# Prologue of the hybrid layer: memory value projection split by contraction rows instead of output columns, with the load, rounding and transpose order rearranged around it

A Trainium2 kernel in raw Bass, reviewed for correctness before it was run.

## The reference

~~~python
import jax, jax.numpy as jnp
from jax import lax
import numpy as np
D_MODEL = 1024
BATCH = 1
SEQ = 512
DEPTH = 1
MEM_LEN = 256
CONV_WIDTH = 512
CONV_K = 3
HG_HEADS = 4
HG_F = 128
HG_I = 128
HG_QK = HG_HEADS * HG_F
HG_WIDTH = HG_HEADS * HG_I
HG_CHUNK = 32
MEM_HEADS = 4
MEM_HEAD_DIM = 128
MEM_WIDTH = MEM_HEADS * MEM_HEAD_DIM
N_BRANCH = 3
BRANCH_WIDTH = 512
D_FF = 4 * D_MODEL
ALPHA = (2.0 * DEPTH) ** 0.25
BETA = (8.0 * DEPTH) ** -0.25
LN_EPS = 1e-5
RMS_EPS = 1e-6
IN_SPLITS = (CONV_WIDTH, CONV_WIDTH, CONV_WIDTH, HG_QK, HG_QK, HG_WIDTH, HG_WIDTH, MEM_WIDTH, D_MODEL, D_MODEL, D_MODEL)
IN_COLS = sum(IN_SPLITS)
kernel_name = "hybrid_conv_hgrn2_memattn_postnorm"
def _layer_norm(x, g, b):
    xf = x.astype(jnp.float32)
    mu = jnp.mean(xf, axis=-1, keepdims=True)
    var = jnp.mean(jnp.square(xf - mu), axis=-1, keepdims=True)
    y = (xf - mu) * lax.rsqrt(var + LN_EPS) * g.astype(jnp.float32) + b.astype(jnp.float32)
    return y.astype(x.dtype)
def _short_conv_mixer(gate_b, gate_c, h, conv_w):
    u = gate_c * h
    seq = u.shape[1]
    u_pad = jnp.pad(u, ((0, 0), (CONV_K - 1, 0), (0, 0)))
    y = u_pad[:, 0:seq] * conv_w[0]
    for tap in range(1, CONV_K):
        y = y + u_pad[:, tap:tap + seq] * conv_w[tap]
    return gate_b * y
def _hgrn2_mixer(q, f_logit, i, g, lb, norm_w):
    bsz, seq, _ = q.shape
    n_chunk = seq // HG_CHUNK
    f32 = jnp.float32
    fl = f_logit.astype(f32)
    lb = lb.astype(f32)
    sig = jax.nn.sigmoid(fl)
    log_f = jnp.log(lb + (1.0 - lb) * sig)
    k = (1.0 - lb) * jax.nn.sigmoid(-fl)
    def to_chunks(t, d):
        return t.reshape(bsz, n_chunk, HG_CHUNK, HG_HEADS, d).transpose(0, 3, 1, 2, 4)
    qc = to_chunks(jax.nn.silu(q.astype(f32)), HG_F)
    kc = to_chunks(k, HG_F)
    vc = to_chunks(i.astype(f32), HG_I)
    bc = jnp.cumsum(to_chunks(log_f, HG_F), axis=3)
    b_ref = bc[:, :, :, HG_CHUNK // 2 - 1:HG_CHUNK // 2, :]
    b_last = bc[:, :, :, -1:, :]
    causal = jnp.tril(jnp.ones((HG_CHUNK, HG_CHUNK), dtype=bool))
    scores = jnp.einsum('bhntf,bhnsf->bhnts', qc * jnp.exp(bc - b_ref), kc * jnp.exp(b_ref - bc))
    scores = jnp.where(causal, scores, 0.0)
    o_intra = jnp.einsum('bhnts,bhnsv->bhntv', scores, vc)
    q_in = qc * jnp.exp(bc)
    k_out = kc * jnp.exp(b_last - bc)
    decay = jnp.exp(b_last[:, :, :, 0, :])
    def step(state, xs):
        q_n, k_n, v_n, dec_n = xs
        o_n = jnp.einsum('bhtf,bhfv->bhtv', q_n, state)
        state = dec_n[..., None] * state + jnp.einsum('bhsf,bhsv->bhfv', k_n, v_n)
        return state, o_n
    xs = (jnp.moveaxis(q_in, 2, 0), jnp.moveaxis(k_out, 2, 0), jnp.moveaxis(vc, 2, 0), jnp.moveaxis(decay, 2, 0))
    init = jnp.zeros((bsz, HG_HEADS, HG_F, HG_I), f32)
    _, o_inter = lax.scan(step, init, xs)
    o = o_intra + jnp.moveaxis(o_inter, 0, 2)
    o = o.transpose(0, 2, 3, 1, 4).reshape(bsz, seq, HG_HEADS, HG_I)
    o = o * lax.rsqrt(jnp.mean(o * o, axis=-1, keepdims=True) + RMS_EPS) * norm_w.astype(f32)
    o = o.reshape(bsz, seq, HG_WIDTH) * jax.nn.silu(g.astype(f32))
    return o.astype(q.dtype)
def _memory_attention(q, mem_k, mem_v):
    bsz, seq, _ = q.shape
    qh = q.reshape(bsz, seq, MEM_HEADS, MEM_HEAD_DIM)
    kh = mem_k.reshape(bsz, MEM_LEN, MEM_HEADS, MEM_HEAD_DIM)
    vh = mem_v.reshape(bsz, MEM_LEN, MEM_HEADS, MEM_HEAD_DIM)
    s = jnp.einsum('bthd,bmhd->bhtm', qh, kh).astype(jnp.float32) * (MEM_HEAD_DIM ** -0.5)
    p = jax.nn.softmax(s, axis=-1).astype(vh.dtype)
    o = jnp.einsum('bhtm,bmhd->bthd', p, vh)
    return o.reshape(bsz, seq, MEM_WIDTH)
def _hybrid_layer(x, mem, lb, w_in, conv_w, hg_norm_w, w_mem_k, w_mem_v, w_branch, b_gate, w_o,
                  ln1_g, ln1_b, w_up, w_down, ln2_g, ln2_b):
    bsz, seq, _ = x.shape
    proj = jnp.einsum('bsd,dc->bsc', x, w_in)
    split_idx = [int(v) for v in np.cumsum(IN_SPLITS)[:-1]]
    cb, cc, ch, hq, hf, hi, hg, mq, ga, gb, gc = jnp.split(proj, split_idx, axis=-1)
    y_a = _short_conv_mixer(cb, cc, ch, conv_w)
    y_b = _hgrn2_mixer(hq, hf, hi, hg, lb, hg_norm_w)
    y_c = _memory_attention(mq, jnp.einsum('bmd,dw->bmw', mem, w_mem_k), jnp.einsum('bmd,dw->bmw', mem, w_mem_v))
    b_ga, b_gb, b_gc = jnp.split(b_gate, N_BRANCH, axis=-1)
    merged = (jax.nn.sigmoid(ga + b_ga) * jnp.einsum('bsw,wd->bsd', y_a, w_branch[0])
              + jax.nn.sigmoid(gb + b_gb) * jnp.einsum('bsw,wd->bsd', y_b, w_branch[1])
              + jax.nn.sigmoid(gc + b_gc) * jnp.einsum('bsw,wd->bsd', y_c, w_branch[2]))
    mixed = jnp.einsum('bsd,de->bse', merged, w_o)
    x = _layer_norm(ALPHA * x + mixed, ln1_g, ln1_b)
    h = jnp.square(jax.nn.relu(jnp.einsum('bsd,df->bsf', x, w_up)))
    x = _layer_norm(ALPHA * x + jnp.einsum('bsf,fd->bsd', h, w_down), ln2_g, ln2_b)
    return x
def setup_inputs(seed: int = 0) -> dict:
    key = jax.random.key(seed)
    ks = jax.random.split(key, 20)
    nrm = jax.random.normal
    f32 = jnp.float32
    return {
        'x': nrm(ks[0], (BATCH, SEQ, D_MODEL), f32),
        'mem': nrm(ks[1], (BATCH, MEM_LEN, D_MODEL), f32),
        'lower_bounds': 0.02 * nrm(ks[2], (DEPTH, HG_QK), f32),
        'w_in': nrm(ks[3], (DEPTH, D_MODEL, IN_COLS), f32) * D_MODEL ** -0.5,
        'conv_w': nrm(ks[4], (DEPTH, CONV_K, CONV_WIDTH), f32) * CONV_K ** -0.5,
        'hg_norm_w': 1.0 + 0.02 * nrm(ks[5], (DEPTH, HG_I), f32),
        'w_mem_k': nrm(ks[6], (DEPTH, D_MODEL, MEM_WIDTH), f32) * D_MODEL ** -0.5,
        'w_mem_v': nrm(ks[7], (DEPTH, D_MODEL, MEM_WIDTH), f32) * (D_MODEL ** -0.5 * BETA),
        'w_branch': nrm(ks[8], (DEPTH, N_BRANCH, BRANCH_WIDTH, D_MODEL), f32) * (BRANCH_WIDTH ** -0.5 * BETA),
        'b_gate': 0.02 * nrm(ks[9], (DEPTH, N_BRANCH * D_MODEL), f32),
        'w_o': nrm(ks[10], (DEPTH, D_MODEL, D_MODEL), f32) * (D_MODEL ** -0.5 * BETA),
        'ln1_g': 1.0 + 0.02 * nrm(ks[11], (DEPTH, D_MODEL), f32),
        'ln1_b': 0.02 * nrm(ks[12], (DEPTH, D_MODEL), f32),
        'w_up': nrm(ks[13], (DEPTH, D_MODEL, D_FF), f32) * (D_MODEL ** -0.5 * BETA),
        'w_down': nrm(ks[14], (DEPTH, D_FF, D_MODEL), f32) * (D_FF ** -0.5 * BETA),
        'ln2_g': 1.0 + 0.02 * nrm(ks[15], (DEPTH, D_MODEL), f32),
        'ln2_b': 0.02 * nrm(ks[16], (DEPTH, D_MODEL), f32),
    }
def reference(x, mem, lower_bounds, w_in, conv_w, hg_norm_w, w_mem_k, w_mem_v, w_branch, b_gate, w_o,
              ln1_g, ln1_b, w_up, w_down, ln2_g, ln2_b):
    lb_soft = jax.nn.softmax(lower_bounds.astype(jnp.float32), axis=0)
    lb_all = jnp.cumsum(lb_soft, axis=0) - lb_soft[0:1]
    for layer in range(DEPTH):
        x = _hybrid_layer(x, mem, lb_all[layer], w_in[layer], conv_w[layer], hg_norm_w[layer],
                          w_mem_k[layer], w_mem_v[layer], w_branch[layer], b_gate[layer], w_o[layer],
                          ln1_g[layer], ln1_b[layer], w_up[layer], w_down[layer], ln2_g[layer], ln2_b[layer])
    return x
_drawn_inputs = setup_inputs
def setup_inputs(seed=0):
    import zlib
    import numpy as np
    out = dict(_drawn_inputs(seed))
    spreads = {}
    factors = {'mem': 6.068,
     'hg_norm_w': 64.0,
     'w_mem_k': 6.932,
     'w_mem_v': 5.81,
     'b_gate': 8.0,
     'ln1_g': 7.595,
     'ln1_b': 7.854,
     'ln2_g': 8.165,
     'ln2_b': 8.173}
    for name, (base, spread) in spreads.items():
        noise = np.random.default_rng([zlib.crc32(name.encode()), seed]).standard_normal(out[name].shape)
        drawn = base * np.exp(spread * noise) if base else spread * noise
        out[name] = __import__('jax').numpy.asarray(drawn.astype(out[name].dtype))
    for name, factor in factors.items():
        out[name] = (out[name] * factor).astype(out[name].dtype)
    return out
~~~

## The kernel before

This version passed the check below.

Parts that the change does not touch are left out, as marked.

~~~python
from contextlib import ExitStack
import concourse.bass as bass
from concourse import mybir
F32 = mybir.dt.float32
F32R = mybir.dt.float32r
U32 = mybir.dt.uint32
ALU = mybir.AluOpType
ACT = mybir.ActivationFunctionType
AX_X = mybir.AxisListType.X
P = 128
T = 512
D = 1024
KD = D // P
M = 256
WID = 512
HEADS = WID // P
TB = T // P
C = 32
NCH = T // C
QD = P // C
DFF = 4 * D
DEPTH = 1
ALPHA = (2.0 * DEPTH) ** 0.25
LN_EPS = 1e-5
RMS_EPS = 1e-6
SCALE = float(P) ** -0.5
SLAB = 2048
MAIN = 4
COL = dict(cb=0, cc=WID, ch=2 * WID, q=3 * WID, f=4 * WID, v=5 * WID, g=6 * WID, mq=7 * WID, gate=8 * WID)
PROJ = ["mq", "f", "q", "v", "g", "cc", "ch", "cb"]
S_PROJ, N_PROJ = 4, len(PROJ)
S_GATE, N_GATE = S_PROJ + 2 * N_PROJ, 6
S_OUT = S_GATE + 3 * N_GATE
S_MLP, N_MLP = S_OUT + 4, 11
G_MLP = DFF // D
M_PROJ, M_GATE = 8, 8 + 2 * 16
M_OUT = M_GATE + 3 * 16
M_MLP = M_OUT + 8
AUX_PRO = [("t%d" % i, 4 + i % 4) for i in range(13)]
AUX_HALF = ([("as%d" % b, 4 + b) for b in range(4)] + [("pt%d" % b, 4 + b) for b in range(4)]
            + [("pv0", 4), ("pv1", 5), ("sc0", 4), ("sc1", 5), ("ko0", 6), ("ko1", 7), ("kv0", 6), ("kv1", 7)]
            + [("out0", 4), ("out1", 5), ("ms0", 6), ("ms1", 7)])
AUX_LN = [("x%d%d" % (b, j), 4 + 2 * (b % 2) + j) for b in range(TB) for j in range(2)]
PRODUCTS = ("m1", "m5", "m6", "m3", "m2", "m7", "m4")
FORM_OF = dict(m1=0, m2=1, m5=2, m7=3, m6=4, m3=5, m4=0)
FORMS = 6
UP_SLABS = 4
PAIRS = 4
DOWN_BANK = dict(m1=4, m6=4, m7=4, m4=4, m5=6, m3=6, m2=0)
DOWN_OPENS = ("m1", "m5", "m2")
LAST_READ = dict(m6="m1", m7="m6", m4="m7", m3="m5")
SHARED = ((2, 0), (2, 1), (3, 0), (0, 0))
LAST_BLOCKS = (2, 3, 0)
LAST_FOUR = (("m7", 0), ("m4", 0), ("m7", 1), ("m4", 1))
# ... lines 55 to 79 left out
PRO = Aux(AUX_PRO, [])
HALF = Aux(AUX_HALF, [(AUX_PRO, 1)])
LNT = Aux(AUX_LN, [(AUX_PRO, 1), (AUX_HALF, 2)])
def build(nc, x, mem, lower_bounds, w_in, conv_w, hg_norm_w, w_mem_k, w_mem_v, w_branch, b_gate, w_o,
          ln1_g, ln1_b, w_up, w_down, ln2_g, ln2_b, out):
    ds = bass.ds
    with ExitStack() as ctx:
        def sb(name, shape, dt=F32):
            return ctx.enter_context(nc.sbuf_tensor(name, shape, dt))
        def sem(name):
            return ctx.enter_context(nc.semaphore(name))
# ... lines 91 to 102 left out
        PT_ROW = (6, 7, 10, 11)
# ... lines 104 to 142 left out
        h_kept = small[:, 8192:9216].rearrange("p (j t) -> p j t", j=PAIRS)
        form_hi, form_lo = (y.rearrange("p (f a) t -> p f (a t)", f=FORMS) for y in (y_hi, y_lo))
        ident = sb("ident", [P, P])
        ones = sb("ones", [P, P], F32R)
        scan_keep = sb("scan_keep", [P, T], mybir.dt.uint8)
        causal = sb("causal", [P, P], U32)
        par = sb("par", [P, 41])
        CONV_W, LB, NORM_W = 24, 36, 40
        lbw = sb("lbw", [P, 6, HEADS])
        eps = sb("eps", [P, 2])
        smx = sb("smx", [P, 4, TB, 2])
        decay = sb("decay", [P, 2 * TB, QD])
        decays = sb("decays", [P, 2 * TB, QD + 1])
        stats = sb("stats", [P, 2, 6])
        mv = sb("mv", [P, 2])
        lnw = sb("lnw", [P, 2])
        last_norm = lbw[:, 0:3, :]
        bank = [ctx.enter_context(nc.psum_tensor("bank%d" % n, [P, T], F32))[:, :] for n in range(8)]
        small_landed = sem("small_landed")
        mem_landed = [sem("mem_landed%d" % j) for j in range(4)]
        front_landed = [sem("front_landed%d" % j) for j in range(6)]
        value_landed = [sem("value_landed0"), sem("value_landed1")]
        x_landed = [sem("x_landed0"), sem("x_landed1")]
        slab_landed = [sem("slab_landed0"), sem("slab_landed1")]
        x_again = sem("x_again")
        ln_landed = sem("ln_landed")
        stored = sem("stored")
        slab_hi = sem("slab_hi")
        slab_lo = sem("slab_lo")
        tile_done = sem("tile_done")
        main_read = [sem("main_read%d" % n) for n in range(MAIN)]
        aux_done = sem("aux_done")
        aux_read = {b: sem("aux_read%d" % b) for b in range(4, 8)}
        names = """ident_ready consts_ready lb_diff lb_exp lb_ready transposed_hi negmax_ready probs_ready vhalf_ready
            logf_ready diffs_ready exps_ready sig_q operands attn_hi khalf_ready half_hi qm_rounded pt_rounded sq_split sig_g
            conv_hi sq_ready rstd_ready hgrn_ready hgrn_hi branch_split merge_done merged_hi
            merged_split var_ready std_ready x1_ready x1_hi resid_ready
            y_ready dve_chain pool_chain state_step conv_tapped ln_step front_hi front_lo""".split()
        (ident_ready, consts_ready, lb_diff, lb_exp, lb_ready, transposed_hi, negmax_ready, probs_ready, vhalf_ready,
         logf_ready, diffs_ready, exps_ready, sig_q, operands, attn_hi, khalf_ready, half_hi, qm_rounded, pt_rounded, sq_split, sig_g,
         conv_hi, sq_ready, rstd_ready, hgrn_ready, hgrn_hi, branch_split, merge_done, merged_hi,
         merged_split, var_ready, std_ready, x1_ready, x1_hi, resid_ready,
         y_ready, dve_chain, pool_chain, state_step, conv_tapped, ln_step, front_hi, front_lo) = (sem(n) for n in names)
# ... lines 186 to 195 left out
        OPERANDS = 10
# ... lines 197 to 200 left out
        OUT_ROUND = 22
        def mlp_round(g):
            return g * 4 + 24
        def main_of(eng, rnd, t):
            eng.wait_ge(tile_done, rnd * MAIN + (t + 1))
            return bank[t % MAIN]
        def main_copied(eng, rnd, t):
            eng.wait_ge(main_read[t % MAIN], rnd + (t // MAIN + 1))
        def aux_of(eng, phase, name, it=0):
            eng.wait_ge(aux_done, phase.done(name, it))
# ... lines 211 to 230 left out
        def _(sp):
            def load(s, r, src, k):
                if not isinstance(s, int) or s >= 2:
                    sp.wait_ge(slab_lo, s - 1)
                if len(src.shape) == 4:
                    src = src.rearrange("p k n c -> p k (n c)")
                sp.dma_start(raw[:, r, :].rearrange("p (k c) -> p k c", k=k), src).then_inc(slab_landed[r], 16)
            for j in range(4):
                part = slice(j * 256, (j + 1) * 256)
                sp.dma_start(mem_tok[:, :, part], mem[0].rearrange("(b p) d -> p b d", p=P)[:, :, part])\
                    .then_inc(mem_landed[j], 16)
                part = slice(2 * j, 2 * j + 2)
                sp.dma_start(raw[:, 0, :].rearrange("p (k c) -> p k c", k=KD)[:, part], wmk[:, part, 0:256])\
                    .then_inc(front_landed[j], 16)
            for e in range(2):
                part = slice(e * KD // 2, (e + 1) * KD // 2)
                sp.dma_start(raw[:, 1, :].rearrange("p (k c) -> p k c", k=KD)[:, part], wmk[:, part, 256:512])\
                    .then_inc(front_landed[4 + e], 16)
            def x_load(e):
                part = slice(e * WID, (e + 1) * WID)
                sp.dma_start(x_tok[:, :, part], x_t[:, :, part]).then_inc(x_landed[e], 16)
            for e in range(2):
                x_load(e)
                sp.dma_start(raw_v[:, e].rearrange("p (k c) -> p k c", k=KD), wmv[:, :, e * 256:(e + 1) * 256])\
                    .then_inc(value_landed[e], 16)
            for to, rows_of in ((par_rows[0:24], b_gate[0].rearrange("(r p) -> r p", p=P)),
                                (par_rows[24:36], conv_w[0].rearrange("t (r p) -> (t r) p", p=P)),
                                (par_rows[36:40], lower_bounds[0].rearrange("(r p) -> r p", p=P)),
                                (par_rows[40:41], hg_norm_w)):
                sp.dma_start(to, rows_of).then_inc(small_landed, 16)
            with sp.Fori(0, 2) as half:
                for j, name in enumerate(PROJ):
                    n = half + COL[name] // 256
                    load(half * N_PROJ + (S_PROJ + j), j % 2, win_256[:, :, ds(n, 1), :], KD)
            with sp.Fori(0, 3) as i:
                for h in range(2):
                    for j in range(2):
                        load(i * N_GATE + (S_GATE + 3 * h + j), (3 * h + j) % 2,
                             win[:, :, ds(i * D + (COL["gate"] + h * WID + j * 256), 256)], KD)
                    load(i * N_GATE + (S_GATE + 3 * h + 2), (3 * h + 2) % 2,
                         wbr[:, ds(i * HEADS, HEADS), h * WID:(h + 1) * WID], HEADS)
            sp.wait_ge(branch_split, 8)
            sp.dma_start(resid, x_t).then_inc(x_again, 16)
            for n, v in enumerate((ln1_g, ln1_b, ln2_g, ln2_b)):
                sp.dma_start(ln_par[:, n, :], v.to_broadcast((P, D))).then_inc(ln_landed, 16)
            for e in range(2):
                for h in range(2):
                    load(S_OUT + 2 * e + h, h, wout[:, 4 * h:4 * h + 4, e * WID:(e + 1) * WID], 4)
            def direct(g, d, src, k):
                n = S_MLP + 5 * g + d
                if n < S_MLP + 2:
                    sp.wait_ge(slab_lo, n - 1)
                else:
                    before = 5 * g + d - 2
                    sp.wait_ge(slab_lo, direct_slab(before // 5, before % 5) + 1)
                sp.dma_start(raw[:, n % 2, :].rearrange("p (k c) -> p k c", k=k), src).then_inc(slab_landed[n % 2], 16)
            def up_load(g, j):
                direct(g, j, wup[:, :, g * D + j * 256:g * D + (j + 1) * 256], KD)
            for g in range(G_MLP):
# ... lines 290 to 293 left out
                else:
                    sp.wait_ge(slab_lo, down_slab(g - 1, "m4") + 1)
                sp.dma_start(as_block(raw_a), down_block(g, 1, 1)).then_inc(a_landed, 16)
                if g:
                    sp.wait_ge(slab_lo, down_slab(g - 1, "m7") + 1)
                sp.dma_start(as_block(raw_b), down_block(g, 2, 2)).then_inc(b_landed, 16)
                if g == 0:
# ... lines 301 to 307 left out
            def store(b, e):
                part = slice(e * WID, (e + 1) * WID)
                sp.dma_start(out_t[b][:, part], resid[:, b, part]).then_inc(stored, 16)
            for n, (b, e) in enumerate(SHARED):
                if n == 2:
# ... lines 313 to 324 left out
        def _(pool):
# ... lines 326 to 345 left out
            for half in range(2):
                def parts(src, high, low, n, ready):
                    pool.tensor_copy(high, src).then_inc(half_hi, 1)
                    pool.wait_ge(half_hi, n)
                    pool.tensor_tensor(low, src, high.bitcast(F32), ALU.subtract).then_inc(ready, 1)
                if half == 0:
                    for t in range(4):
# ... lines 353 to 375 left out
                    .then_inc(shared_ready, 1)
        @block.scalar
        def _(act):
            def hi(s, slot, tiles=None):
                r = slot_raw[0]
                if tiles is not None:
                    act.wait_ge(tile_done, tiles)
                act.wait_ge(slab_landed[r], s * 8 - (16 + 8 * r))
                act.activation(w_hi[:, slot, :], raw[:, r, :], ACT.Copy).then_inc(slab_hi, 1)
                slot_raw[0] = 1 - r
            slot_raw = [0]
            def part_hi(slot, part, landed, ready):
                act.wait_ge(landed, 16)
                act.activation(w_hi[:, slot, part], raw[:, slot, part], ACT.Copy).then_inc(ready, 1)
            for j in range(4):
                src = aux_of(act, PRO, "t%d" % j).rearrange("p (k m) -> p k m", k=2)
                act.activation(memt_hi[:, 2 * j:2 * j + 2, :], src, ACT.Copy).then_inc(transposed_hi, 1)
                part_hi(0, slice(j * WID, (j + 1) * WID), front_landed[j], front_hi if j < 3 else slab_hi)
            part_hi(1, slice(0, SLAB // 2), front_landed[4], front_hi)
            part_hi(1, slice(SLAB // 2, SLAB), front_landed[5], slab_hi)
            def value_hi(e):
                act.wait_ge(value_landed[e], 16)
                act.activation(w_hi[:, 2 + e, :], raw_v[:, e], ACT.Copy).then_inc(slab_hi, 1)
            def x_parts(ks):
                for k in ks:
                    act.activation(x_hi[:, k, :], aux_of(act, PRO, "t%d" % (4 + k)), ACT.Copy)\
                        .then_inc(transposed_hi, 1)
            value_hi(0)
            for s in range(4):
                if s == 2:
                    x_parts(range(0, 4))
                    value_hi(1)
                    x_parts(range(4, KD))
                    hi(4, 0, 2)
                elif s == 3:
                    hi(5, 1, 4)
                for c in range(2):
                    src = main_of(act, 0, 2 * s + c)[:, 0:M]
                    dst = mem_k[:, 2 * s + c, :] if s < 2 else mem_v[:, c, (s - 2) * 256:(s - 1) * 256]
                    act.activation(dst, src, ACT.Copy).then_inc(main_read[(2 * s + c) % MAIN], 1)
            act.wait_ge(lb_diff, 1)
            act.activation(lbw[:, 1, :], lbw[:, 0, :], ACT.Exp).then_inc(lb_exp, 1)
            with act.Fori(0, 2) as half:
                s0 = half * N_PROJ + S_PROJ
                rnd = proj_round(half)
                def hi_next(r):
                    hi(s0 + (r + 2), (r + 2) % 4, rnd * MAIN + (2 * r - 2))
                hi_next(0)
                act.wait_ge(slab_lo, s0 + 3)
                for h in range(2):
                    act.activation(qm_hi[:, h, :], main_of(act, rnd, h), ACT.Copy).then_inc(qm_rounded, 1)
                hi_next(1)
                for h in range(2):
                    t = main_of(act, rnd, 2 + h)
                    act.activation(lf[:, h, :], t, ACT.Sigmoid)
                    act.activation(kk[:, h, :], t, ACT.Sigmoid, scale=-1.0).then_inc(main_read[2 + h], 1)
                main_copied(act, rnd, 3)
                act.wait_ge(lb_ready, 1)
                for h in range(2):
                    act.activation(lf[:, h, :], lf[:, h, :], ACT.Ln, bias=lbw[:, 4, ds(half * 2 + h, 1)],
                                   scale=lbw[:, 5, ds(half * 2 + h, 1)]).then_inc(logf_ready, 1)
# ... lines 437 to 444 left out
                for h in range(2):
                    act.activation(qq[:, h, :], main_of(act, rnd, 4 + h), ACT.Sigmoid).then_inc(sig_q, 1)
                act.wait_ge(diffs_ready, half * 2 + 1)
                act.activation(ee, aa, ACT.Exp).then_inc(exps_ready, 1)
# ... lines 449 to 452 left out
                for b in range(TB):
                    act.activation(y_hi[:, PT_ROW[b], :], aux_of(act, HALF, "pt%d" % b, half), ACT.Copy).then_inc(pt_rounded, 1)
                hi_next(3)
                for j in range(2):
                    t = main_of(act, rnd, 6 + j).rearrange("p (b h v) -> p b h v", b=2, h=2)
                    act.activation(v_tok[:, 2 * j:2 * j + 2], t, ACT.Copy).then_inc(main_read[2 + j], 1)
                aux_of(act, HALF, "pv1", half)
                for h in range(2):
                    act.activation(y_hi[:, ds(half * 2 + (8 + h), 1), :], bank[4 + h],
                                   ACT.Copy).then_inc(attn_hi, 1)
                hi_next(4)
                act.wait_ge(operands, half * OPERANDS + 7)
                for h in range(2):
                    act.activation(silu_g[:, h, :], main_of(act, rnd, 8 + h), ACT.Sigmoid).then_inc(sig_g, 1)
                hi_next(5)
                for h in range(2):
                    act.activation(conv_u[:, h, :], main_of(act, rnd, 10 + h), ACT.Copy)\
                        .then_inc(main_read[2 + h], 1)
                    if h == 0:
                        for g in range(2):
                            t = aux_of(act, HALF, "ko%d" % g, half).rearrange("p (b f) -> p b f", b=TB)
                            act.activation(kout_t[:, g], t, ACT.Copy).then_inc(aux_read[6 + g], 1)
                hi_next(6)
                hi_next(7)
# ... lines 477 to 495 left out
            def gates(i, last):
# ... lines 497 to 501 left out
                for h in range(2):
                    for j in range(2):
# ... lines 504 to 506 left out
                        for t in (2 * j, 2 * j + 1):
                            act.activation(tiles4[:, t, :], main_of(act, rnd, 8 * h + t), ACT.Sigmoid,
                                           bias=par[:, ds(i * 8 + (4 * h + t), 1)]).then_inc(main_read[t], 1)
                    if last and h == 1:
                        merged_parts(0)
                    hi_gate(3 * h + 2)
            def merged_parts(h):
                for k in range(4 * h, 4 * h + 4):
                    act.wait_ge(merge_done, 1 + 2 * KD + k + 1)
                    act.activation(y_hi[:, k, :], merged[:, k, :], ACT.Copy).then_inc(merged_hi, 1)
            with act.Fori(0, 2) as i:
                gates(i, False)
# ... lines 519 to 525 left out
            def x1_parts(b):
                for j in range(2):
                    t = aux_of(act, LNT, "x%d%d" % (b, j)).rearrange("p (k t) -> p k t", k=4)
                    act.activation(x_hi[:, 4 * j:4 * j + 4, b * P:(b + 1) * P], t, ACT.Copy).then_inc(x1_hi, 1)
            norm(0)
            norm(1)
# ... lines 532 to 538 left out
            x1_parts(3)
            def split(s, src):
                act.activation(w_hi[:, (s - S_MLP) % 4, :], src, ACT.Copy).then_inc(slab_hi, 1)
            def direct_hi(g, d):
                n = S_MLP + 5 * g + d
                act.wait_ge(slab_landed[n % 2], 16 * (n // 2 - 1))
                split(direct_slab(g, d), raw[:, n % 2, :])
            def up_hi(g, j):
                if g == 0:
                    act.wait_ge(tile_done, mlp_round(0) * MAIN)
                else:
                    act.wait_ge(down_done, made(g - 1, PRODUCTS[3 + j], 1))
# ... lines 551 to 584 left out
            def forms_to_hi(g, j):
                act.wait_ge(forms_made, 4 * g + j + 1)
                act.activation(form_hi[:, :, j * 256:(j + 1) * 256], h_forms[:, 1:7, :], ACT.Copy).then_inc(forms_hi, 1)
            def mlp(g):
                if g == 0:
# ... lines 590 to 626 left out
        def _(dve):
            raw_slot = [0]
            def lo(s, slot):
                r = raw_slot[0]
                dve.wait_ge(slab_hi, s + 1)
                dve.tensor_tensor(w_lo[:, slot, :], raw[:, r, :], w_hi[:, slot, :].bitcast(F32), ALU.subtract)\
                    .then_inc(slab_lo, 1)
                raw_slot[0] = 1 - r
            def low_of(dst, src, high):
                return dve.tensor_tensor(dst, src, high.bitcast(F32), ALU.subtract)
            def part_lo(slot, part, high, n, ready):
                dve.wait_ge(high, n)
                low_of(w_lo[:, slot, part], raw[:, slot, part], w_hi[:, slot, part]).then_inc(ready, 1)
            for j in range(4):
                dve.wait_ge(transposed_hi, j + 1)
                src = bank[PRO.bank["t%d" % j]].rearrange("p (k m) -> p k m", k=2)
                low_of(memt_lo[:, 2 * j:2 * j + 2, :], src, memt_hi[:, 2 * j:2 * j + 2, :])\
                    .then_inc(aux_read[PRO.bank["t%d" % j]], 1)
                part = slice(j * WID, (j + 1) * WID)
                if j < 3:
                    part_lo(0, part, front_hi, j + 1, front_lo)
                else:
                    part_lo(0, part, slab_hi, 1, slab_lo)
            part_lo(1, slice(0, SLAB // 2), front_hi, 4, front_lo)
            part_lo(1, slice(SLAB // 2, SLAB), slab_hi, 2, slab_lo)
            def value_lo(e):
                dve.wait_ge(slab_hi, 2 + e + 1)
                low_of(w_lo[:, 2 + e, :], raw_v[:, e], w_hi[:, 2 + e, :]).then_inc(slab_lo, 1)
            def x_parts(ks):
                for k in ks:
                    n = "t%d" % (4 + k)
                    dve.wait_ge(transposed_hi, 4 + k + 1)
                    low_of(x_lo[:, k, :], bank[PRO.bank[n]], x_hi[:, k, :]).then_inc(aux_read[PRO.bank[n]], 1)
            value_lo(0)
            x_parts(range(0, 4))
            value_lo(1)
            x_parts(range(4, KD))
            lo(4, 0)
            lo(5, 1)
            dve.tensor_copy(par[:], aux_of(dve, PRO, "t12")[:, 0:41]).then_inc(aux_read[4], 1)
            aux_copied(dve, PRO, "t12")
            lb_raw = par[:, LB:LB + HEADS]
            dve.tensor_tensor(lbw[:, 0, :], lb_raw, lb_raw, ALU.subtract).then_inc(lb_diff, 1)
            dve.wait_ge(lb_exp, 1)
            dve.reciprocal(lbw[:, 2, :], lbw[:, 1, :]).then_inc(dve_chain, 1)
            dve.wait_ge(dve_chain, 1)
            dve.tensor_tensor(lbw[:, 3, :], lbw[:, 1, :], lbw[:, 2, :], ALU.mult).then_inc(dve_chain, 1)
            dve.wait_ge(dve_chain, 2)
            dve.tensor_tensor(lbw[:, 4, :], lbw[:, 3, :], lbw[:, 3, :], ALU.subtract).then_inc(dve_chain, 1)
# ... lines 676 to 679 left out
            CHAIN_HALF = 15
            STATES_HALF = 4
            with dve.Fori(0, 2) as half:
# ... lines 683 to 694 left out
                for h in range(2):
                    dve.wait_ge(qm_rounded, half * 2 + (h + 1))
                    low_of(qm_lo[:, h, :], bank[h], qm_hi[:, h, :]).then_inc(main_read[h], 1)
                lo(s0 + 3, 3)
                for b in range(TB):
# ... lines 700 to 724 left out
                for h in range(2):
                    dve.wait_ge(sig_q, half * 2 + (h + 1))
                    dve.tensor_tensor(qq[:, h, :], qq[:, h, :], bank[h], ALU.mult).then_inc(main_read[h], 1)
                for b in range(TB):
                    dve.wait_ge(pt_rounded, half * TB + (b + 1))
# ... lines 730 to 745 left out
                for h in range(2):
                    dve.wait_ge(attn_hi, half * 2 + (h + 1))
                    r = ds(half * 2 + (8 + h), 1)
                    low_of(y_lo[:, r, :], bank[4 + h].unsqueeze(1), y_hi[:, r, :]).then_inc(aux_read[4 + h], 1)
                dve.wait_ge(operands, half * OPERANDS + 7)
                k_out = lf.rearrange("p h (b c) -> p (h b) c", b=TB)
# ... lines 752 to 768 left out
                for h in range(2):
                    aux_of(dve, HALF, "sc%d" % h, half)
                    dve.wait_ge(sig_g, half * 2 + (h + 1))
                    dve.tensor_tensor(silu_g[:, h, :], silu_g[:, h, :], bank[h], ALU.mult)\
                        .then_inc(main_read[h], 1)
                seen = causal[:].unsqueeze(1).to_broadcast((P, TB, P))
                for h in range(2):
# ... lines 776 to 797 left out
                for h in range(2):
                    main_copied(dve, rnd, 10 + h)
                    dve.tensor_tensor(conv_u[:, h, :], conv_u[:, h, :], main_of(dve, rnd, 12 + h), ALU.mult)\
                        .then_inc(main_read[h], 1)
                    if h == 0:
                        for g in range(2):
                            dve.wait_ge(sq_ready, half * 2 + (g + 1))
                            low_of(sq_lo[:, g, :], sq_all[:, g, :], sq_hi[:, g, :]).then_inc(sq_split, 1)
                for h in range(2):
                    main_copied(dve, rnd, 12 + h)
# ... lines 808 to 819 left out
                for h in range(2):
                    dve.wait_ge(conv_tapped, half * 2 + (h + 1))
                    t = main_of(dve, rnd, 14 + h)
                    dve.tensor_tensor(conv_y[:, h, :], conv_y[:, h, :], t, ALU.mult).then_inc(main_read[2 + h], 1)
                for h in range(2):
                    r = ds(half * 2 + h, 1)
                    dve.wait_ge(conv_hi, half * 2 + (h + 1))
                    low_of(y_lo[:, r, :], conv_y[:, h:h + 1, :], y_hi[:, r, :]).then_inc(branch_split, 1)
                for h in range(2):
                    dve.wait_ge(rstd_ready, half * 2 + (h + 1))
# ... lines 830 to 836 left out
                for h in range(2):
                    r = ds(half * 2 + (4 + h), 1)
                    dve.wait_ge(hgrn_hi, half * 2 + (h + 1))
                    low_of(y_lo[:, r, :], o_norm[:, h:h + 1, :], y_hi[:, r, :]).then_inc(branch_split, 1)
                assert chain[0] == CHAIN_HALF, chain
            def gates(i, last):
# ... lines 843 to 923 left out
            def step(ins):
                ins.then_inc(form_step, 1)
                steps[0] += 1
                dve.wait_ge(form_step, steps[0])
            def mlp_lo(s, src):
                dve.wait_ge(slab_hi, s + 1)
                low_of(w_lo[:, (s - S_MLP) % 4, :], src, w_hi[:, (s - S_MLP) % 4, :]).then_inc(slab_lo, 1)
            def up_lo(g, j):
                mlp_lo(S_MLP + g * N_MLP + j, raw[:, (S_MLP + 5 * g + j) % 2, :])
# ... lines 933 to 955 left out
            def forms_lo(g, j):
                dve.wait_ge(forms_hi, 4 * g + j + 1)
                part = slice(j * 256, (j + 1) * 256)
                low_of(form_lo[:, :, part], h_forms[:, 1:7, :], form_hi[:, :, part]).then_inc(forms_ready, 1)
            def half_two(b, e):
                buf = smx if b < 2 else decay
# ... lines 962 to 1077 left out
        def _(pe):
            def begin(rnd, t):
                r = rnd + t // MAIN
                if not isinstance(r, int) or r > 0:
                    pe.wait_ge(main_read[t % MAIN], r)
                return bank[t % MAIN]
            def begin_aux(phase, name, it=0):
# ... lines 1085 to 1087 left out
                return bank[phase.bank[name]]
            def slab(s):
                pe.wait_ge(slab_lo, s + 1)
            def three(dst, a, b, first, last, goes_on=False):
                pe.matmul(dst, a[0], b[0], start=first, stop=False, skip_group_check=goes_on)
                pe.matmul(dst, a[0], b[1], start=False, stop=False, skip_group_check=goes_on)
                return pe.matmul(dst, a[1], b[0], start=False, stop=last, skip_group_check=goes_on)
            def w_part(slot, at, n):
                return w_hi[:, slot, at:at + n], w_lo[:, slot, at:at + n]
            def both(hi_, lo_, *at):
                return hi_[at], lo_[at]
            ALL = slice(None)
            def mem_transposed(j):
                pe.wait_ge(mem_landed[j], 16)
                t = begin_aux(PRO, "t%d" % j)
                for k in range(2):
                    for b in range(2):
                        c = (2 * j + k) * P
                        tr = pe.transpose(t[:, (2 * k + b) * P:(2 * k + b + 1) * P], mem_tok[:, b, c:c + P],
                                          ident[:])
                tr.then_inc(aux_done, 1)
            def x_transposed(ks):
                for k in ks:
                    t = begin_aux(PRO, "t%d" % (4 + k))
                    for b in range(TB):
                        tr = pe.transpose(t[:, b * P:(b + 1) * P], x_tok[:, b, k * P:(k + 1) * P], ident[:])
                    tr.then_inc(aux_done, 1)
            def keep_busy(n):
                for _ in range(n):
                    pe.transpose(bank[3][:, 0:P], ident[:], ident[:])
            pe.wait_ge(ident_ready, 1)
            keep_busy(10)
            mem_transposed(0)
            for j in range(4):
                if j < 3:
                    mem_transposed(j + 1)
                if j < 2:
                    keep_busy(8 - 4 * j)
                aux_copied(pe, PRO, "t%d" % j)
                if j < 3:
                    pe.wait_ge(front_lo, j + 1)
                else:
                    slab(0)
                for c in range(2):
                    t = (bank[c] if j else begin(0, c))[:, 0:M]
                    for k in range(2 * j, 2 * j + 2):
                        mm = three(t, w_part(0, k * 256 + c * P, P), both(memt_hi, memt_lo, ALL, k),
                                   k == 0, k == KD - 1)
                    if j == 3:
                        mm.then_inc(tile_done, 1)
            for c in range(2):
                t = begin(0, 2 + c)[:, 0:M]
                for k in range(KD):
                    if c == 0 and k == 0:
                        pe.wait_ge(front_lo, 4)
                    if c == 0 and k == KD // 2:
                        slab(1)
                    mm = three(t, w_part(1, k * 256 + c * P, P), both(memt_hi, memt_lo, ALL, k),
                               k == 0, k == KD - 1)
                mm.then_inc(tile_done, 1)
            for s in range(2, 4):
                if s == 2:
                    pe.wait_ge(x_landed[0], 16)
                    x_transposed(range(0, 4))
                slab(s)
                for c in range(2):
                    if s == 2 and c == 1:
                        pe.wait_ge(x_landed[1], 16)
                        x_transposed(range(4, KD))
                    t = begin(0, 2 * s + c)[:, 0:M]
                    for k in range(KD):
                        mm = three(t, both(memt_hi, memt_lo, ALL, k, slice(c * P, (c + 1) * P)),
                                   w_part(s, k * 256, 256), k == 0, k == KD - 1)
                    mm.then_inc(tile_done, 1)
            pe.wait_ge(small_landed, 64)
            pe.transpose(begin_aux(PRO, "t12")[:, 0:41], par_rows, ident[0:41, 0:41]).then_inc(aux_done, 1)
            def feature_part(dst, tokens, slot, c):
                for k in range(KD):
                    mm = three(dst[:, tokens], w_part(slot, k * 256 + c * P, P), both(x_hi, x_lo, ALL, k, tokens),
                               k == 0, k == KD - 1)
                return mm
            def feature_tile(rnd, t, slot, c, among=None):
                dst = begin(rnd, t)
                for k in range(KD):
                    mm = three(dst, w_part(slot, k * 256 + c * P, P), both(x_hi, x_lo, ALL, k),
                               k == 0, k == KD - 1)
                    if k == KD - 1:
                        mm.then_inc(tile_done, 1)
                    if among is not None:
                        among(k)
            for k in range(4, 12):
                aux_copied(pe, PRO, "t%d" % k)
            with pe.Fori(0, 2) as half:
                rnd = proj_round(half)
                s0 = half * N_PROJ + S_PROJ
# ... lines 1183 to 1208 left out
                for j in range(2):
                    dst = begin(rnd, 6 + j)
                    for b in range(2):
                        for k in range(KD):
                            mm = three(dst[:, b * 256:(b + 1) * 256],
                                       both(x_hi, x_lo, ALL, k, blk(2 * j + b)), w_part(3, k * 256, 256),
                                       k == 0, k == KD - 1)
                    mm.then_inc(tile_done, 1)
                pe.wait_ge(vhalf_ready, half + 1)
                for b in range(TB):
# ... lines 1219 to 1300 left out
            with pe.Fori(0, 3) as i:
                rnd = gate_round(i)
                s0 = i * N_GATE + S_GATE
                for h in range(2):
# ... lines 1305 to 1311 left out
                    for c in range(4):
                        dst = begin(rnd, 8 * h + 4 + c)
                        for k in range(HEADS):
                            mm = three(dst, w_part(2, k * WID + c * P, P),
                                       both(y_hi, y_lo, ALL, ds(i * HEADS + k, 1)), k == 0, k == HEADS - 1)
                        mm.then_inc(tile_done, 1)
            def token_chunk(dst, b, e, k, slots):
                return three(dst, both(y_hi, y_lo, ALL, k, slice(b * P, (b + 1) * P)),
                             w_part(slots[e][k // 4], (k % 4) * WID, WID), k == 0, k == KD - 1)
            def token_tiles(rnd, t0, slots, first):
                for b in range(TB):
                    for e in range(2):
                        dst = begin(rnd, t0 + 2 * b + e)
                        for k in range(KD):
                            if b == 0:
                                first(e, k)
                            mm = token_chunk(dst, b, e, k, slots)
                        mm.then_inc(tile_done, 1)
            def x1_transposed(b):
                pe.wait_ge(x1_ready, 2 * (b + 1))
# ... lines 1332 to 1345 left out
            for b in range(TB):
                for e in range(2):
                    begun = b < 2 and e == 0
                    dst = bank[2 * b] if begun else begin(OUT_ROUND, 2 * b + e)
                    for k in range(4 if begun else 0, KD):
# ... lines 1351 to 1354 left out
                        mm = token_chunk(dst, b, e, k, out_slots)
                    mm.then_inc(tile_done, 1)
                if b:
                    x1_transposed(b - 1)
# ... lines 1359 to 1427 left out
_INS = ["x", "mem", "lower_bounds", "w_in", "conv_w", "hg_norm_w", "w_mem_k", "w_mem_v", "w_branch", "b_gate",
        "w_o", "ln1_g", "ln1_b", "w_up", "w_down", "ln2_g", "ln2_b"]
def kernel(**inputs):
# ... lines 1431 to 1436 left out
    for name in _INS:
        a = _np.ascontiguousarray(inputs[name])
        arrays[f"in_{name}_dram"] = a
        args.append(nc.dram_tensor(f"in_{name}_dram", a.shape, _mybir.dt.from_np(a.dtype), kind="ExternalInput").ap())
    args.append(nc.dram_tensor("out_dram", inputs["x"].shape, _mybir.dt.float32, kind="ExternalOutput").ap())
# ... lines 1442 to 1445 left out
~~~

## The change

The memory value weights now arrive in four row chunks, each with its own semaphore, so that rounding and matmuls can start once a quarter of the weights is present. Each of the two value slabs holds four contraction chunks across all 512 columns, and the two memory blocks accumulate in banks 0 and 1 over both slabs with 512-wide moving operands. The key projection also starts its second slab on the first half for both tiles, and transposes and copies are reordered so that TensorE, ScalarE and VectorE wait less. The semaphore totals that the loops count on stay as they were at the end of the prologue, so the loops that follow need no change.

~~~diff
--- before.py
+++ after.py
@@ -160,9 +160,9 @@
         bank = [ctx.enter_context(nc.psum_tensor("bank%d" % n, [P, T], F32))[:, :] for n in range(8)]
         small_landed = sem("small_landed")
         mem_landed = [sem("mem_landed%d" % j) for j in range(4)]
         front_landed = [sem("front_landed%d" % j) for j in range(6)]
-        value_landed = [sem("value_landed0"), sem("value_landed1")]
+        value_landed = [sem("value_landed%d" % n) for n in range(4)]
         x_landed = [sem("x_landed0"), sem("x_landed1")]
         slab_landed = [sem("slab_landed0"), sem("slab_landed1")]
         x_again = sem("x_again")
         ln_landed = sem("ln_landed")
@@ -249,11 +249,15 @@
             def x_load(e):
                 part = slice(e * WID, (e + 1) * WID)
                 sp.dma_start(x_tok[:, :, part], x_t[:, :, part]).then_inc(x_landed[e], 16)
             for e in range(2):
-                x_load(e)
-                sp.dma_start(raw_v[:, e].rearrange("p (k c) -> p k c", k=KD), wmv[:, :, e * 256:(e + 1) * 256])\
-                    .then_inc(value_landed[e], 16)
+                for n in range(2 * e, 2 * e + 2):
+                    part = slice(2 * (n % 2), 2 * (n % 2) + 2)
+                    sp.dma_start(raw_v[:, e].rearrange("p (k c) -> p k c", k=KD // 2)[:, part],
+                                 wmv[:, 2 * n:2 * n + 2, :]).then_inc(value_landed[n], 16)
+                if e == 0:
+                    x_load(0)
+                    x_load(1)
             for to, rows_of in ((par_rows[0:24], b_gate[0].rearrange("(r p) -> r p", p=P)),
                                 (par_rows[24:36], conv_w[0].rearrange("t (r p) -> (t r) p", p=P)),
                                 (par_rows[36:40], lower_bounds[0].rearrange("(r p) -> r p", p=P)),
                                 (par_rows[40:41], hg_norm_w)):
@@ -393,27 +397,34 @@
                 part_hi(0, slice(j * WID, (j + 1) * WID), front_landed[j], front_hi if j < 3 else slab_hi)
             part_hi(1, slice(0, SLAB // 2), front_landed[4], front_hi)
             part_hi(1, slice(SLAB // 2, SLAB), front_landed[5], slab_hi)
             def value_hi(e):
-                act.wait_ge(value_landed[e], 16)
-                act.activation(w_hi[:, 2 + e, :], raw_v[:, e], ACT.Copy).then_inc(slab_hi, 1)
+                for n in range(2 * e, 2 * e + 2):
+                    part = slice((n % 2) * SLAB // 2, (n % 2 + 1) * SLAB // 2)
+                    act.wait_ge(value_landed[n], 16)
+                    act.activation(w_hi[:, 2 + e, part], raw_v[:, e, part], ACT.Copy)\
+                        .then_inc(slab_hi if n % 2 else front_hi, 1)
             def x_parts(ks):
                 for k in ks:
                     act.activation(x_hi[:, k, :], aux_of(act, PRO, "t%d" % (4 + k)), ACT.Copy)\
                         .then_inc(transposed_hi, 1)
+            def key_copied(t):
+                act.activation(mem_k[:, t, :], main_of(act, 0, t)[:, 0:M], ACT.Copy).then_inc(main_read[t], 1)
+            key_copied(0)
+            key_copied(1)
             value_hi(0)
-            for s in range(4):
-                if s == 2:
-                    x_parts(range(0, 4))
-                    value_hi(1)
-                    x_parts(range(4, KD))
-                    hi(4, 0, 2)
-                elif s == 3:
-                    hi(5, 1, 4)
-                for c in range(2):
-                    src = main_of(act, 0, 2 * s + c)[:, 0:M]
-                    dst = mem_k[:, 2 * s + c, :] if s < 2 else mem_v[:, c, (s - 2) * 256:(s - 1) * 256]
-                    act.activation(dst, src, ACT.Copy).then_inc(main_read[(2 * s + c) % MAIN], 1)
+            key_copied(2)
+            key_copied(3)
+            x_parts(range(0, 4))
+            value_hi(1)
+            x_parts(range(4, KD))
+            hi(4, 0, 2)
+            for c in range(2):
+                act.wait_ge(tile_done, 4 + 2 * (c + 1))
+                for e in (1, 0):
+                    part = slice((1 - e) * 256, (2 - e) * 256)
+                    act.activation(mem_v[:, c, part], bank[c][:, part], ACT.Copy).then_inc(main_read[2 * e + c], 1)
+            hi(5, 1, 4)
             act.wait_ge(lb_diff, 1)
             act.activation(lbw[:, 1, :], lbw[:, 0, :], ACT.Exp).then_inc(lb_exp, 1)
             with act.Fori(0, 2) as half:
                 s0 = half * N_PROJ + S_PROJ
@@ -649,10 +660,16 @@
                     part_lo(0, part, slab_hi, 1, slab_lo)
             part_lo(1, slice(0, SLAB // 2), front_hi, 4, front_lo)
             part_lo(1, slice(SLAB // 2, SLAB), slab_hi, 2, slab_lo)
             def value_lo(e):
-                dve.wait_ge(slab_hi, 2 + e + 1)
-                low_of(w_lo[:, 2 + e, :], raw_v[:, e], w_hi[:, 2 + e, :]).then_inc(slab_lo, 1)
+                for n in range(2 * e, 2 * e + 2):
+                    part = slice((n % 2) * SLAB // 2, (n % 2 + 1) * SLAB // 2)
+                    if n % 2:
+                        dve.wait_ge(slab_hi, 2 + e + 1)
+                    else:
+                        dve.wait_ge(front_hi, 4 + e + 1)
+                    low_of(w_lo[:, 2 + e, part], raw_v[:, e, part], w_hi[:, 2 + e, part])\
+                        .then_inc(slab_lo if n % 2 else front_lo, 1)
             def x_parts(ks):
                 for k in ks:
                     n = "t%d" % (4 + k)
                     dve.wait_ge(transposed_hi, 4 + k + 1)
@@ -1117,13 +1134,11 @@
                     pe.transpose(bank[3][:, 0:P], ident[:], ident[:])
             pe.wait_ge(ident_ready, 1)
             keep_busy(10)
             mem_transposed(0)
+            keep_busy(8)
+            mem_transposed(1)
             for j in range(4):
-                if j < 3:
-                    mem_transposed(j + 1)
-                if j < 2:
-                    keep_busy(8 - 4 * j)
                 aux_copied(pe, PRO, "t%d" % j)
                 if j < 3:
                     pe.wait_ge(front_lo, j + 1)
                 else:
@@ -1134,32 +1149,36 @@
                         mm = three(t, w_part(0, k * 256 + c * P, P), both(memt_hi, memt_lo, ALL, k),
                                    k == 0, k == KD - 1)
                     if j == 3:
                         mm.then_inc(tile_done, 1)
-            for c in range(2):
-                t = begin(0, 2 + c)[:, 0:M]
-                for k in range(KD):
-                    if c == 0 and k == 0:
-                        pe.wait_ge(front_lo, 4)
-                    if c == 0 and k == KD // 2:
-                        slab(1)
-                    mm = three(t, w_part(1, k * 256 + c * P, P), both(memt_hi, memt_lo, ALL, k),
-                               k == 0, k == KD - 1)
-                mm.then_inc(tile_done, 1)
-            for s in range(2, 4):
-                if s == 2:
-                    pe.wait_ge(x_landed[0], 16)
-                    x_transposed(range(0, 4))
-                slab(s)
+                    if c == 0 and j < 2:
+                        mem_transposed(j + 2)
+            for h in range(2):
+                if h == 0:
+                    pe.wait_ge(front_lo, 4)
+                else:
+                    slab(1)
                 for c in range(2):
-                    if s == 2 and c == 1:
-                        pe.wait_ge(x_landed[1], 16)
-                        x_transposed(range(4, KD))
-                    t = begin(0, 2 * s + c)[:, 0:M]
-                    for k in range(KD):
-                        mm = three(t, both(memt_hi, memt_lo, ALL, k, slice(c * P, (c + 1) * P)),
-                                   w_part(s, k * 256, 256), k == 0, k == KD - 1)
-                    mm.then_inc(tile_done, 1)
+                    t = (bank[2 + c] if h else begin(0, 2 + c))[:, 0:M]
+                    for k in range(4 * h, 4 * h + 4):
+                        mm = three(t, w_part(1, k * 256 + c * P, P), both(memt_hi, memt_lo, ALL, k),
+                                   k == 0, k == KD - 1)
+                    if h:
+                        mm.then_inc(tile_done, 1)
+            for e in range(2):
+                pe.wait_ge(x_landed[e], 16)
+                x_transposed(range(4 * e, 4 * e + 4))
+                for c in range(2):
+                    t = bank[c] if e else begin(0, 4 + c)
+                    for k in range(4):
+                        if c == 0 and k == 0:
+                            pe.wait_ge(front_lo, 4 + e + 1)
+                        if c == 0 and k == 2:
+                            slab(2 + e)
+                        mm = three(t, both(memt_hi, memt_lo, ALL, 4 * e + k, slice(c * P, (c + 1) * P)),
+                                   w_part(2 + e, k * WID, WID), e == 0 and k == 0, e == 1 and k == 3)
+                    if e:
+                        mm.then_inc(tile_done, 2)
             pe.wait_ge(small_landed, 64)
             pe.transpose(begin_aux(PRO, "t12")[:, 0:41], par_rows, ident[0:41, 0:41]).then_inc(aux_done, 1)
             def feature_part(dst, tokens, slot, c):
                 for k in range(KD):
~~~

## The check

The check is the build for the chip, then a run in the instruction-level simulator with its race detector on. The run must end, and the outputs must be finite and agree with the reference within bounds. The ways it can end:

A. it passes
B. a data race: two accesses to the same memory (SBUF, PSUM or DRAM) that nothing orders, a PSUM bank conflict among them
C. a semaphore race: a wait that different increments can meet, or an increment or clear that is not ordered with a wait and can change what the wait sees
D. deadlock or hang: instructions wait on each other for ever, whether the build finds the cycle, the simulator stops, or the run times out
E. NaN or inf turns up in an output or on the way
F. wrong values: finite, but they differ from the reference by more than the check allows
G. a read of memory that was never written or still holds another tile's data, or an access out of bounds
H. the build refuses the kernel: no space, an operand or instruction that the hardware rules do not allow, or a check of the builder such as low-precision accumulation
I. the chip stops the program with an error

## The review, before the run

**Value layout.** Chunk `n` loads `wmv[:, 2 * n:2 * n + 2, :]` into rows `2 * (n % 2)` of slab `e = n // 2`. Local row k of slab e is therefore global row 4e+k. TensorE pairs `memt[4 * e + k]` with `w_part(2 + e, k * WID, WID)`, which matches. The output is 128 by 512 fp32, exactly one bank. Start is set only at e=0, k=0 and stop only at e=1, k=3. The transposes between them go to banks 4–7, so bank c's accumulation survives.

**front and slab counts.**
- `front_hi`: three key parts, then 4 for the first half of slab 1, then 5 and 6 from `value_hi`. VectorE waits `4 + e + 1`, which is 5 and 6.
- `front_lo` runs the same way, and TensorE waits 5 and 6 before k=0.
- Columns 0:1024 hold k=0,1, and `slab(2 + e)` at k=2 covers the rest.
- `slab_hi` and `slab_lo` still rise once per slab, so `load`, `hi` and `lo` keep their numbers. Each of these semaphores has one incrementing engine.

**tile_done.** Keys give 1 to 4. `then_inc(tile_done, 2)` gives 6 and 8. ScalarE waits 6 and 8. `hi(4, 0, 2)` and `hi(5, 1, 4)` still mean that the key slots are free. In the first loop trip, `hi_next(0)` waits 6 before overwriting slot 2. All slab-2 matmuls precede the one that reaches 6. `hi_next(1)` waits 8 for slot 3, which is the last slab-3 matmul. No visible code waits for 5 or 7.

**main_read.** `key_copied(t)` brings each counter to 1. TensorE's `begin(0, 4 + c)` needs `main_read[c] >= 1` before it overwrites the key tile. The value copies run e=1 first (columns 0:256, `main_read[2 + c]`), then e=0 (columns 256:512, `main_read[c]`). The counter for bank c therefore moves on the last read of bank c, and all four end at 2.

The earlier half-bank read is covered by ScalarE's order. The unchanged code already relies on this where `lf` is read from a tile with no increment ahead of `kk`. Banks 2 and 3 were last read by `key_copied(2)` and `key_copied(3)`, earlier on the same engine.

**GpSimd reader of mem_v.** Its waits lie in omitted lines. If it uses the old tile numbers, half 0 waits for `main_read[0]` and `main_read[1]` to reach 2, which implies that every value column is copied. For half 1, `main_read[2 + c]` alone covers only columns 0:256, but the earlier half-0 waits cover the rest. This is safe under that reading, though it cannot be checked in the visible code.

**Deadlock.**
- ScalarE copies keys 0 and 1, rounds value slab 0, copies keys 2 and 3, handles x 0–3, rounds value slab 1, handles x 4–7, then calls `hi(4)`.
- TensorE finishes keys from slabs 0 and 1 alone. It then transposes x 0–3 and needs slab 2, which ScalarE has queued ahead of anything that waits on the value tiles.
- Transposes 8–11 need x parts 0–3, which precede `value_hi(1)`.
- `hi(5)` now follows the value copies. VectorE's `lo(5)` waits for it, but no value matmul needs `lo(5)`. No cycle appears.

**Transposes and keep_busy.** `aux_done` still counts t0 to t12 in order. Banks 4–7 are fresh for t0–t3. `keep_busy` writes only bank 3, before the key group opens there. Keys in banks 2 and 3 start at k=0 and stop at k=7 across the two h passes.

**Loads.** All four value DMAs go to separate bytes with separate semaphores, and `raw_v` was already filled without waiting. Two more semaphores leave the count below the 256 on the core, of which some are reserved.

**Numerics.** Each value column sums the same products in the same k order.

**Least trusted place.** `mm.then_inc(tile_done, 2)` is the only visible compute increment other than 1. The Trainium skill's front page (Trainium Kernel Development and Optimization) lists compute semaphores as incrementing by 1, so a builder refusal is conceivable. Nothing visible enforces it, and the counts are right. The GpSimd waits come second.

Chances: A 83%, B 4%, C 2%, D 2%, E 1%, F 2%, G 1%, H 4%, I 1%.

Forecast: A

## The result

The version passed the check. It also gave the right result on a Trainium2 chip.

## Which parts matter

Each of these was run through the same check:

- the change without its part at lines 253 to 255 (from `x_load(e)`) of the kernel before: deadlocked ("DeadlockException: Deadlock detected! / simulate(): machine quiescent with 58 timeline(s) still parked — deadlock: /   core 0 I-1388: parked on SemWait { wait: SyncWait { sync_type: semaphore, id: 175, ant_name: Some("front_hi"), wait_mode: sem_ge_imm, wait_value: Some(6), wait_reg: None }, receive_overhead_ns: 7 }")
- the change without its part at lines 653 to 654 (from `dve.wait_ge(slab_hi, 2 + e + 1)`) of the kernel before: deadlocked ("DeadlockException: Deadlock detected! / simulate(): machine quiescent with 56 timeline(s) still parked — deadlock: /   core 0 I-1390: parked on SemWait { wait: SyncWait { sync_type: semaphore, id: 139, ant_name: Some("transposed_hi"), wait_mode: sem_ge_imm, wait_value: Some(9), wait_reg: None }, receive_overhead_ns: 7 }")
- the change without its part at lines 1121 to 1161 (from `for j in range(4):`) of the kernel before: read memory that it had not written, or went out of bounds ("RuntimeError: Attempt to read data for psum tensor bank0 (id: 1) accessed memory that's uninitialized")

## Why

The change moves one split, the value weights, from output columns to contraction rows. Four engines must agree on it, and the three runs with a part left out show that they depend on each other.

**SP and ScalarE.** The new loop starts one DMA for each n from 0 to 3 and ends each with `.then_inc(value_landed[n], 16)`. ScalarE waits `act.wait_ge(value_landed[n], 16)` before it rounds that quarter. With the old loads back, only `value_landed[0]` and `[1]` rise. In code order, ScalarE passes `value_hi(0)` and `x_parts(range(0, 4))`, then meets the wait on `value_landed[2]`. That wait stands before the activation that would raise `front_hi` from 5 to 6. VectorE passes `value_lo(0)` and `x_parts(range(0, 4))`, then waits for 6 in `value_lo(1)`. The run reported exactly `front_hi` with value 6.

**VectorE and TensorE.** `front_lo` stands at 4 after the key slabs and must become 5 and 6. With the old `value_lo` back, it stays at 4. TensorE transposes x 0 to 3, then stops at `pe.wait_ge(front_lo, 4 + e + 1)`, which is 5 for e=0. The transposes of x 4 to 7 come after that wait. ScalarE therefore never gets t8, and `transposed_hi` stays at 8. VectorE, past its old `value_lo(1)`, waits in `x_parts(range(4, KD))` for 4 + 4 + 1 = 9, the value reported.

**TensorE and the readers of PSUM.** ScalarE now copies both halves of `bank[0]` and `bank[1]`. Columns 256:512 of bank 0 are written only because the new tile is the whole `begin(0, 4 + c)`, with `w_part(2 + e, k * WID, WID)` as a 512-wide operand. With the old TensorE code, each value tile ends in `[:, 0:M]`. ScalarE gets its count of 6, reads bank 0 columns 0:256, and then reads 256:512, which nothing has written. The run stopped on `psum tensor bank0`, uninitialised.

**Counts that keep the loops unchanged.** Four key tiles bring `tile_done` to 4. The two value tiles end with `mm.then_inc(tile_done, 2)`, giving 6 and 8, the total that the old eight tiles gave. ScalarE waits `4 + 2 * (c + 1)`. An increment of 1 would leave the wait for 8 without a value tile to meet it (not run).

**Release of the value banks.** `for e in (1, 0):` copies columns 0:256 first and raises `main_read[2 + c]`. Then it copies 256:512 and raises `main_read[c]`. The counter that frees bank c thus moves on its last read. The other order would free it with half unread (not run). Banks 2 and 3 had their last reads in `key_copied(2)` and `key_copied(3)`.

**Accumulation.** A value group opens only at `e == 0 and k == 0` and closes at `e == 1 and k == 3`. Between those, TensorE transposes x into banks 4 to 7. The Trainium skill's page PSUM — Partial Sum Buffer says that the opening matmul clears written-bits only in its own bank. The two value groups, and the two key groups now open together in banks 2 and 3, therefore do not disturb each other. Row chunk 4e+k meets `memt` chunk `4 * e + k` on both sides.

**Not settled.** The runs put back whole parts, so they do not test the copy order, the later `hi(5, 1, 4)` or the moved `keep_busy` by themselves. The reader of `mem_v`, which the review took to be on GpSimd, lies in lines left out. The pass shows that it is ordered, not which wait orders it.

## On a chip

Little is left open, because the version also gave the right result on a Trainium2 chip, the increment of 2 on `tile_done` included. One pass on the chip covers the timings that occurred there.

## The review in hindsight

The forecast of A was right. What decided it was counting with real numbers: `front_hi` and `front_lo` at 5 and 6, `tile_done` at 4, 6 and 8, and all four `main_read` counters at 2. The matching of slab row k to `memt` chunk 4e+k closed the layout.

The place it trusted least, `then_inc(tile_done, 2)`, was accepted by the build, the simulator and the chip. The 4% for a refusal rested on a general rule that the review itself noted nothing visible enforces.

One small gap: it noted that the output fills exactly one bank. It did not say that ScalarE's copy of columns 256:512 depends on this, which the run with the old TensorE code showed.

## What to carry to other kernels

When a load is split into more pieces, check that every count an engine waits for is still raised by its producer, and that no engine reads a piece before a wait that covers it: two of the runs here hung because one engine kept the old pieces. When tiles are merged, check that the total of the done-counter still matches the waits of later loops, and that the reader's columns are all written. Where one engine reads a bank in two copies, the counter that frees the bank must not rise before the last of them.
